# A change to a kernel

A Trainium2 kernel in raw Bass. Each change is traced through the code before it is run; then its result is given, and at the end why.

## The inputs

From the reference program:

~~~python
D_MODEL = 1024
BATCH = 1
SEQ = 256
DEPTH = 2
GRID_W = 64
CTX_LEN = 256
HEAD_DIM = 64
ROPE_BASE = 10000.0
NORM_EPS = 1e-6
GN_EPS = 1e-5
NEG_INF = -1e30
NA_HEADS = D_MODEL // HEAD_DIM // 2
NA_ROWS = 8
NA_COLS = 16
RET_HEADS = D_MODEL // HEAD_DIM // 2
RET_CHUNK = 128
W_A = NA_HEADS * HEAD_DIM
W_B = RET_HEADS * HEAD_DIM
AB_SPLITS = (W_A, 2 * W_A, 3 * W_A, 3 * W_A + W_B, 3 * W_A + 2 * W_B, 3 * W_A + 3 * W_B)
AB_IN = 3 * W_A + 4 * W_B
AB_OUT = W_A + W_B
SWA_Q_HEADS = D_MODEL // HEAD_DIM
SWA_KV_HEADS = 4
SWA_WINDOW = 128
SWA_Q_W = SWA_Q_HEADS * HEAD_DIM
SWA_KV_W = SWA_KV_HEADS * HEAD_DIM
SWA_IN = SWA_Q_W + 2 * SWA_KV_W
SWA_OUT = SWA_Q_W
PEER_HEADS = 8
PEER_KEYS = 128
PEER_EXPERTS = PEER_KEYS * PEER_KEYS
PEER_TOPK = 16
PEER_QDIM = 256
PEER_BLOCK = 128
kernel_name = 'hybrid_na_retention_swa_peer'
_drawn_inputs = setup_inputs
def setup_inputs(seed: int = 0) -> dict:
    key = jax.random.key(seed)
    ks = jax.random.split(key, 24)
    f32 = jnp.float32
    n_even = (DEPTH + 1) // 2
    n_odd = DEPTH // 2
    nrm = lambda k, shape, s: jax.random.normal(k, shape, f32) * s
    base_decay = jnp.log(-jnp.log1p(-jnp.power(2.0, -5.0 - jnp.arange(RET_HEADS, dtype=f32))))
    return {
        'x': nrm(ks[0], (BATCH, SEQ, D_MODEL), 1.0),
        'c': nrm(ks[1], (BATCH, D_MODEL), 1.0),
        'ctx': nrm(ks[2], (BATCH, CTX_LEN, D_MODEL), 1.0),
        'c_ctx': nrm(ks[3], (D_MODEL,), 1.0),
        'mod_w': nrm(ks[4], (DEPTH, D_MODEL, 6 * D_MODEL), D_MODEL ** -0.5),
        'mod_b': nrm(ks[5], (DEPTH, 6 * D_MODEL), 0.02),
        'norm1_g': 1.0 + nrm(ks[6], (DEPTH, D_MODEL), 0.02),
        'norm2_g': 1.0 + nrm(ks[7], (DEPTH, D_MODEL), 0.02),
        'ab_w_in': nrm(ks[8], (n_even, D_MODEL, AB_IN), D_MODEL ** -0.5),
        'ab_w_out': nrm(ks[9], (n_even, AB_OUT, D_MODEL), AB_OUT ** -0.5),
        'na_q_norm': 1.0 + nrm(ks[10], (n_even, HEAD_DIM), 0.02),
        'na_k_norm': 1.0 + nrm(ks[11], (n_even, HEAD_DIM), 0.02),
        'na_rpb': nrm(ks[12], (n_even, NA_HEADS, 2 * NA_ROWS - 1, 2 * NA_COLS - 1), 0.1),
        'ret_log_decay': base_decay[None, None, :] + nrm(ks[13], (n_even, 2, RET_HEADS), 0.05),
        'swa_w_in': nrm(ks[14], (n_odd, D_MODEL, SWA_IN), D_MODEL ** -0.5),
        'swa_w_out': nrm(ks[15], (n_odd, SWA_OUT, D_MODEL), SWA_OUT ** -0.5),
        'swa_q_norm': 1.0 + nrm(ks[16], (n_odd, HEAD_DIM), 0.02),
        'swa_k_norm': 1.0 + nrm(ks[17], (n_odd, HEAD_DIM), 0.02),
        'swa_sink': nrm(ks[18], (n_odd, SWA_Q_HEADS), 0.5),
        'peer_w_q': nrm(ks[19], (DEPTH, D_MODEL, PEER_HEADS * PEER_QDIM), D_MODEL ** -0.5),
        'peer_sub_keys': nrm(ks[20], (DEPTH, PEER_HEADS, 2, PEER_KEYS, PEER_QDIM // 2), (PEER_QDIM // 2) ** -0.5),
        'peer_u': nrm(ks[21], (DEPTH, PEER_EXPERTS, D_MODEL), D_MODEL ** -0.5),
        'peer_v': nrm(ks[22], (DEPTH, PEER_EXPERTS, D_MODEL), 0.5),
    }
def setup_inputs(seed=0):
    import zlib
    import numpy as np
    out = dict(_drawn_inputs(seed))
    spreads = {}
    factors = {'na_q_norm': 5.492,
     'na_k_norm': 4.765,
     'na_rpb': 3.386,
     'swa_q_norm': 8.0,
     'swa_k_norm': 8.0,
     'swa_sink': 8.0}
    for name, (base, spread) in spreads.items():
        noise = np.random.default_rng([zlib.crc32(name.encode()), seed]).standard_normal(out[name].shape)
        drawn = base * np.exp(spread * noise) if base else spread * noise
        out[name] = __import__('jax').numpy.asarray(drawn.astype(out[name].dtype))
    for name, factor in factors.items():
        out[name] = (out[name] * factor).astype(out[name].dtype)
    return out
~~~

## The kernel

This version passes the check below. Parts that the changes do not touch are left out, as marked.

~~~python
from contextlib import ExitStack
import numpy as np
import concourse.bass as bass
from concourse import mybir
ALU = mybir.AluOpType
ACT = mybir.ActivationFunctionType
AX = mybir.AxisListType.X
F32 = mybir.dt.float32
U32 = mybir.dt.uint32
P = 128
D = 1024
KC = D // P
TOK = 256
NT = 2 * TOK // P
HD = 64
# ... lines 16 to 19 left out
LOWEST = -3.4e38
HEADS0 = 8
HEADS1, KV1 = 16, 4
BLK = 512
# ... lines 24 to 39 stand in the diff
    tok = np.arange(TOK)
    nf = HD // 4
    inv = np.power(10000.0, -np.arange(nf) / nf)
    ang = np.concatenate([(tok // GRID_W)[:, None] * inv, (tok % GRID_W)[:, None] * inv], axis=1)
    rope = np.concatenate([np.cos(ang), -np.sin(ang), np.sin(ang)], axis=1)
    t[:, T_ROPE:T_DIST] = rope.reshape(2, P, 96).transpose(1, 0, 2).reshape(P, 192)
    i, j = np.arange(TOK)[None, :], np.arange(TOK)[:, None]
# ... lines 47 to 53 stand in the diff
    kr = min(NA_ROWS, rows)
    t = np.arange(TOK)
    r, c = t // GRID_W, t % GRID_W
    r0 = np.clip(r - kr // 2, 0, rows - kr)
    c0 = np.clip(c - NA_COLS // 2, 0, GRID_W - NA_COLS)
# ... lines 59 to 69 left out
def backbone(nc, a, out):
    with ExitStack() as ctx:
        def sb(name, shape, dt=F32):
            return ctx.enter_context(nc.sbuf_tensor(name, shape, dt))
        def sem(name):
            return ctx.enter_context(nc.semaphore(name))
        PASS = [(0, [2, 3]), (0, [0, 1]), (1, [0]), (1, [1])]
# ... lines 77 to 79 left out
        for l, tl in NORM:
# ... lines 81 to 91 left out
        ITEMS, I_OF = [], []
        for l, tl in PASS:
# ... lines 94 to 97 left out
        T_OF = np.cumsum([0] + [len(tl) for _, tl in PASS]).tolist()
# ... lines 99 to 105 left out
        X = sb("resid", [P, NT, D])
        W = sb("wring", [P, NW, 2048])
        G2 = sb("g2_rows", [P, 2, D])
        TB = sb("table", [P, T_END])
        VC = sb("vec_cols", [P, P])
        MC = [sb(f"mod_cols{l}", [P, 48, 2]) for l in range(2)]
        SC = sb("silu_c", [P, 2, KC])
        gains = sb("gains", [P, 4, HD])
# ... lines 114 to 125 stand in the diff
        EZ = sb("exp_sum", [P, 3, NR])
        ri = sb("route_idx", [P, 3, TOPK], U32)
# ... lines 128 to 141 stand in the diff
        KA = view(2048, 4096, "p (w c n) -> p w c n", w=2, c=4)
        VA = view(6144, 4096, "p (w t n) -> p w t n", w=2, t=NT)
        SK = view(0, 2048, "p (h n) -> p h n", h=16)
# ... lines 145 to 147 left out
        O = view(10240, 2048, "p (t n) -> p t n", t=2)
        XN = O
        HT = view(12288, 2048, "p (k n) -> p k n", k=KC)
        M0 = 14336
        SQ = view(M0, 1024, "p (b n) -> p b n", b=2)
        QN = view(M0 + 1024, 1024, "p (b n) -> p b n", b=2)
        T1, T2 = AR[:, M0 + 2048:M0 + 2560], AR[:, M0 + 2560:M0 + 3072]
        PB = view(M0, 1024, "p (b n) -> p b n", b=2)
        PT = view(M0 + 1024, 1024, "p (b k n) -> p b k n", b=2, k=4)
        NB = view(M0 + 3072, 1024, "p (b t n) -> p b t n", b=2, t=2)
# ... lines 158 to 170 left out
        QTB = view(M0, 512, "p (b n) -> p b n", b=2)
        ld_tab, ld_x, ld_row, ld_g = sem("ld_tab"), sem("ld_x"), sem("ld_row"), sem("ld_g")
        setup_t, setup_sc, dv = sem("setup_t"), sem("setup_sc"), sem("dve_chain")
        lg_e, lg_done = sem("lg_e"), sem("lg_done")
        w_in = [sem(f"w_in{i}") for i in range(NW)]
        mod_mm, mod_row, mod_tr, mc_done = sem("mod_mm"), sem("mod_row"), sem("mod_tr"), sem("mc_done")
        row_mm, row_ev = sem("row_mm"), sem("row_ev")
        n_ms, n_rt, n_rs = sem("n_ms"), sem("n_rt"), sem("n_rs")
        n1_xn, n1_tr, n1_ev = sem("n1_xn"), sem("n1_tr"), sem("n1_ev")
        pr_half, pr_mm, pr_free, pr_sq, pr_ms = sem("pr_half"), sem("pr_mm"), sem("pr_free"), sem("pr_sq"), sem("pr_ms")
        pr_rt, pr_qn, pr_tr, pr_ev, pr_gate = sem("pr_rt"), sem("pr_qn"), sem("pr_tr"), sem("pr_ev"), sem("pr_gate")
        at_s, at_max, at_exp, at_tr = sem("at_s"), sem("at_max"), sem("at_exp"), sem("at_tr")
        at_pT, at_pv, at_o = sem("at_pT"), sem("at_pv"), sem("at_o")
        nb_in = [sem(f"nb_in{i}") for i in range(2)]
        rt_arg, rt_exp, rt_dc, rt_s = sem("rt_arg"), sem("rt_exp"), sem("rt_dc"), sem("rt_s")
        rt_m, rt_pv, rt_var, rt_sd, rt_o = sem("rt_m"), sem("rt_pv"), sem("rt_var"), sem("rt_sd"), sem("rt_o")
        op_tr, op_ev, op_half, op_mm, op_x = sem("op_tr"), sem("op_ev"), sem("op_half"), sem("op_mm"), sem("op_x")
        sk_in, n2_h, n2_tr, n2_ev = sem("sk_in"), sem("n2_h"), sem("n2_tr"), sem("n2_ev")
        pq_mm, pq_ev, ps_mm, tp_done = sem("pq_mm"), sem("pq_ev"), sem("ps_mm"), sem("tp_done")
        routed, exps_done = sem("routed"), sem("exps_done")
# ... lines 191 to 197 stand in the diff
                blocks.append(((kind, n, b, half), kind, l, b, split, half, freed[half]))
        for n in range(4):
# ... lines 200 to 205 left out
        def out_groups(p):
            nt, o0 = len(PASS[p][1]), 2 * T_OF[p]
# ... lines 208 to 228 left out
        def c_norm(j):
            return [2.0] + [0.5 * len(NORM[j][1])] * 4
        def c_proj(j):
            u0, u1 = U_OF[j]
            return [7.2] * (u1 - u0) + [0.5] * 2
# ... lines 234 to 238 left out
        def c_out(p):
            nt = len(PASS[p][1])
# ... lines 241 to 247 stand in the diff
                for s in spread(costs, first, last):
                    out[s] = out.get(s, 0) + 1
            return out
        S1 = TOPK * 8
# ... lines 252 to 258 stand in the diff
                  4: table_of((c_prep(2)[READY[2]:], 4 * S1 + 1, 4 * S1 + 13), (c3, 4 * S1 + 13, 4 * S1 + 6 * TOPK + 8))}
        def chain(*steps):
            for s in steps:
                yield from s
        def beside(main, other):
            for _ in main:
# ... lines 265 to 268 left out
        def ready(p, steps):
            for _ in range(READY[p]):
                next(steps)
            return steps
# ... lines 273 to 278 stand in the diff
            sp.dma_start(TB[:, :], a["table"]).then_inc(ld_tab, 16)
            sm = W[:, 2, :]
# ... lines 281 to 287 left out
            for n, (_, kind, l, b, split, half, _) in enumerate(blocks):
# ... lines 289 to 297 left out
                cols = 512 if split == "K" else 256
                sp.dma_start(W[:, n % NW, :].rearrange("p (k n) -> p k n", n=cols),
                             w.rearrange("(k p) n -> p k n", p=P)).then_inc(w_in[n % NW], 16)
            sp.wait_ge(tile_added, len(TILE))
            sp.dma_start(out.rearrange("b (t p) d -> p (b t) d", p=P), X[:, 0:2, :]).then_inc(st_out, 16)
# ... lines 303 to 327 stand in the diff
                return nc.tensor.transpose(dst, src, ident[0:n, 0:n])
            def ada(l, blocks_of_ada):
                for b in blocks_of_ada:
                    if l == 0 and b >= 5:
                        pe.wait_ge(mod_row, b)
                    for half in range(2):
                        w = w_wait(pe, ("mod", l, b, half)).rearrange("p (k n) -> p k n", n=256)
                        for k in range(KC):
                            mm = nc.tensor.matmul(MP(l, b)[:, half * 256:(half + 1) * 256], SC[:, :, k], w[:, k, :],
                                                  start=k == 0, stop=k == KC - 1)
                        mm.then_inc(mod_mm, 1)
# ... lines 339 to 343 left out
            def mod_turn(l, b):
# ... lines 345 to 347 left out
                for jj in range(4):
                    j = 4 * b + jj
                    mm = turn(MT(l)[:, 2 * j:2 * j + 2], MR(l, b)[:, jj * P:(jj + 1) * P], 2)
                mm.then_inc(mod_tr, 1)
            def row(p, which):
# ... lines 353 to 357 left out
                for k in range(KC):
                    mm = nc.tensor.matmul(PS[:, 4 + k // 4, (k % 4) * P:(k % 4 + 1) * P],
# ... lines 360 to 492 left out
            def outp(p):
# ... lines 494 to 500 left out
                for n in range(2 * nt):
                    t, q = tl[n // 2], n % 2
                    if n >= 2:
                        pe.wait_ge(op_ev, 2 * t0 + n - 1)
                    for c in range(4):
                        mm = turn(PS[:, 2 + n % 2, c * P:(c + 1) * P], O[:, t % 2, (4 * q + c) * P:(4 * q + c + 1) * P])
                    mm.then_inc(op_tr, 1)
                    yield
                pe.wait_ge(op_ev, 2 * (t0 + nt))
                for u in range(2 * nt):
                    b, t = u // nt, tl[u % nt]
                    if u >= 2:
                        pe.wait_ge(op_x, 2 * t0 + u - 1)
                    for half in range(2):
                        w = w_wait(pe, ("out", p, b, half)).rearrange("p (k n) -> p k n", n=512)
                        for k in range(4):
                            mm = nc.tensor.matmul(PS[:, u % 2, :], HT[:, 4 * half + k, (t % 2) * P:(t % 2 + 1) * P], w[:, k, :],
                                                  start=half + k == 0, stop=half + k == 4)
                        mm.then_inc((op_half, op_mm)[half], 1)
                    yield
            def prep(p):
                l, tl = PASS[p]
                nt, t0 = len(tl), T_OF[p]
                for which in ("g2", "A2", "sh2"):
                    if (p, which) in ROW:
                        row(p, which)
# ... lines 527 to 542 stand in the diff
                    if hp < 16:
                        n = 16 * p + hp
                        w = w_wait(pe, ("wq", p, hp // 4, hp % 4 // 2)).rearrange("p (k n) -> p k n", n=256)
                        if hp >= 2:
                            pe.wait_ge(pq_ev, n - 1)
                        for k in range(KC):
                            mm = nc.tensor.matmul(PS[:, hp % 2, 0:nt * P], w[:, k, (hp % 2) * P:(hp % 2 + 1) * P],
                                                  HT[:, k, lo:lo + nt * P], start=k == 0, stop=k == KC - 1)
                        mm.then_inc(pq_mm, 1)
                    if hp >= 1:
# ... lines 553 to 556 left out
                        for e in range(nt):
                            mm = nc.tensor.matmul(PS[:, 2 + m % 2, e * P:(e + 1) * P], QTB[:, m % 2, e * P:(e + 1) * P],
                                                  SK[:, m, :], start=True, stop=True)
                        mm.then_inc(ps_mm, 1)
                    yield
            def gathers(T0, T1_, steps):
# ... lines 563 to 578 stand in the diff
            pe.wait_ge(ld_row, 80)
            turn(PS[:, 6, 0:P], W[:, 2, 0:P]).then_inc(setup_t, 1)
            turn(PS[:, 7, 0:16], W[0:16, 2, P:2 * P], 16).then_inc(setup_t, 1)
            pe.wait_ge(setup_sc, 1)
            for _ in chain(ada(0, range(4)), norm1(0), proj(0), beside(chain(attn(0), ret(0)), ada(0, range(4, 12))), outp(0)):
# ... lines 584 to 592 left out
        def _(act):
# ... lines 594 to 617 left out
            def proj(j):
                u0, u1 = U_OF[j]
                for u in range(u0, u1 + 2):
# ... lines 621 to 635 left out
                    if m >= u0 and UNITS[m][3] in TURNED:
# ... lines 637 to 645 left out
                        nc.scalar.activation(dst, PS[:, 2 + n % 2, :].rearrange("p (c n) -> p c n", c=4), ACT.Copy,
                                             scale=HD ** -0.5 if kind in ("q", "rq") else 1.0).then_inc(pr_ev, 1)
                    yield
            def attn(p):
# ... lines 650 to 654 left out
                if l == 0:
                    nc.scalar.activation(O[:, :, 512:1024], O[:, :, 512:1024], ACT.Silu).then_inc(pr_gate, 1)
# ... lines 657 to 660 left out
                for i in range(i0, i1 + 2):
                    if i < i1:
                        _, h, t = ITEMS[i]
                        nk = TOK if t >= 2 else 2 * TOK
                        act.wait_ge(at_max, i + 1)
                        if i - 2 >= i0:
                            act.wait_ge(at_tr, i - 1)
# ... lines 668 to 676 stand in the diff
                act.wait_ge(lg_done, 1)
                for h in range(HEADS0 + 1):
                    if h < HEADS0:
                        act.wait_ge(rt_arg, HEADS0 * p + h + 1)
                        if p == 0:
                            if h >= 2:
                                act.wait_ge(rt_m, h - 1)
                            nc.scalar.activation(DC[:, h % 2, :], DT[:, 0, :], ACT.Exp).then_inc(rt_exp, 1)
                        else:
# ... lines 686 to 689 left out
                            nc.scalar.activation(DT[:, 1, :], dist, ACT.Exp, scale=LG[:, 1, 8 + h:9 + h],
                                                 bias=LG[:, 2, 8 + h:9 + h]).then_inc(rt_exp, 1)
# ... lines 692 to 695 left out
            def outp(p):
                l, tl = PASS[p]
                nt, t0 = len(tl), T_OF[p]
                yield
                for n in range(2 * nt):
                    t, q = tl[n // 2], n % 2
                    act.wait_ge(op_tr, 2 * t0 + n + 1)
                    if n == 0 and p < 3:
                        act.dma_start(SK, a["subk"][l]).then_inc(sk_in, 16)
                    nc.scalar.activation(HT[:, 4 * q:4 * q + 4, (t % 2) * P:(t % 2 + 1) * P],
                                         PS[:, 2 + n % 2, :].rearrange("p (c n) -> p c n", c=4), ACT.Copy).then_inc(op_ev, 1)
# ... lines 707 to 709 left out
            def prep(p):
                l, tl = PASS[p]
                nt, t0 = len(tl), T_OF[p]
                for _ in range(3):
# ... lines 714 to 724 stand in the diff
                        act.wait_ge(pq_mm, 16 * p + hp + 1)
                        if hp >= 2:
                            act.wait_ge(ps_mm, 16 * p + hp - 1)
                        nc.scalar.activation(QTB[:, hp % 2, 0:nt * P], PS[:, hp % 2, 0:nt * P], ACT.Copy).then_inc(pq_ev, 1)
                    yield
# ... lines 730 to 758 stand in the diff
            for n, name in enumerate(["na_q_norm", "na_k_norm", "swa_q_norm", "swa_k_norm"]):
                act.dma_start(gains[:, n, :], a[name].broadcast_to([P, HD])).then_inc(ld_g, 16)
            act.dma_start(LG[:, 3, :], a["ret_log_decay"].rearrange("a b c -> a (b c)").broadcast_to([P, 16])).then_inc(ld_g, 16)
            act.dma_start(sink[:, 0, :], a["swa_sink"].broadcast_to([P, HEADS1])).then_inc(ld_g, 16)
# ... lines 763 to 765 left out
            nc.scalar.activation(LG[:, 0, :], LG[:, 3, :], ACT.Exp).then_inc(lg_e, 1)
# ... lines 767 to 777 left out
        def _(v):
            count = [0]
            def link(ins):
                count[0] += 1
                ins.then_inc(dv, 1)
                v.wait_ge(dv, count[0])
            def rms(which, n, tl, junk):
                for t in tl:
                    ins = nc.vector.tensor_tensor_reduce(junk(t), X[:, t, :], X[:, t, :], 1.0, 0.0, ALU.mult, ALU.add,
# ... lines 787 to 857 left out
            def part_b(u):
# ... lines 859 to 900 left out
                if kind == "q":
                    nc.vector.tensor_tensor(qn, T1, T2, ALU.add).then_inc(pr_qn, 1)
                    return
                q4 = qn.rearrange("p (h e d) -> p h e d", e=2, d=HD)
                for e in range(2):
                    if t < 2:
                        ins = nc.vector.tensor_tensor(q4[:, :, e, :], heads(T1[:, 0:256]), heads(T2[:, 0:256]), ALU.add)
                    else:
                        ins = nc.vector.tensor_copy(q4[:, :, e, :], heads(base))
                ins.then_inc(pr_qn, 1)
# ... lines 911 to 918 left out
            def attn(p):
                i0, i1 = I_OF[p]
                l = PASS[p][0]
                for i in range(i0, i1 + 2):
                    if i < i1:
# ... lines 924 to 933 stand in the diff
                        nk = TOK if ITEMS[m][2] >= 2 else 2 * TOK
                        v.wait_ge(at_tr, m + 1)
                        if m >= 2:
                            v.wait_ge(at_pv, m - 1)
                        nc.vector.tensor_copy(PT[:, m % 2, 0:nk // P, :], PS[:, 2 + m % 2, 0:nk].rearrange("p (k n) -> p k n", n=P))\
                          .then_inc(at_pT, 1)
                    if i - 2 >= i0:
                        m = i - 2
# ... lines 942 to 950 stand in the diff
                dist = TB[:, T_DIST:T_DIST + 2 * TOK]
                n = HEADS0 * p + h
# ... lines 953 to 956 left out
                nc.vector.tensor_tensor(DT[:, 0, :], DT[:, 0, :], DT[:, 1, :], ALU.add).then_inc(rt_arg, 1)
            def ret(p):
# ... lines 959 to 962 left out
                for h in range(HEADS0 + 1):
                    if h < HEADS0:
# ... lines 965 to 971 left out
                        for w in range(per):
                            v.wait_ge(rt_s, RET[p] + per * h + w + 1)
                            nc.vector.tensor_tensor(ST[:, h % 2, w, :], PS[:, 2 * (h % 2) + w, :],
                                                    DC[:, h % 2 if p == 0 else w, :], ALU.mult).then_inc(rt_m, 1)
# ... lines 976 to 997 left out
            def outp(p):
# ... lines 999 to 1006 left out
                for u in range(2 * nt):
# ... lines 1008 to 1011 left out
                    nc.vector.tensor_tensor(xs, xs, YT[:, u % 2, :], ALU.add).then_inc(op_x, 1)
                    v.wait_ge(op_x, 2 * t0 + u + 1)
                    yield
            def prep(p):
                l, tl = PASS[p]
                nt, t0 = len(tl), T_OF[p]
                if (p, "g2") in ROW:
                    if p == 2:
                        v.wait_ge(tile_added, 2)
# ... lines 1021 to 1027 left out
                if t0 + nt > 3:
                    v.wait_ge(u_dot, S1 * (t0 + nt - 3))
                rms("n2", p, tl, lambda t: H2[:, (t0 + tl.index(t)) % 3, :])
                for e, t in enumerate(tl):
                    h2 = H2[:, (t0 + e) % 3, :]
                    link(nc.vector.scalar_tensor_tensor(out=h2, in0=X[:, t, :], scalar=st[:, 3, t:t + 1],
                                                        in1=ROWS2[:, 0, :], op0=ALU.mult, op1=ALU.mult))
# ... lines 1035 to 1048 stand in the diff
                        for s, tv, ti, sp_ in todo:
                            nc.vector.max_index(ti[:, 0:8], tv[:, 0:8], s)
                            ins = nc.vector.match_replace(sp_, tv[:, 0:8], s, LOWEST)
                        link(ins)
                        for s, tv, ti, sp_ in todo:
                            ins = nc.vector.max(tv[:, 8:16], sp_)
                        link(ins)
                        for s, tv, ti, sp_ in todo:
                            ins = nc.vector.max_index(ti[:, 8:16], tv[:, 8:16], sp_)
                        ins.then_inc(tp_done, 1)
                        v.wait_ge(tp_done, 16 * p + m + 1)
                    yield
            def route(g):
                T, h = divmod(g, 8)
                vals, idx = TOPV[:, T % 3, 2 * h:2 * h + 2, :], TOPI[:, T % 3, 2 * h:2 * h + 2, :]
                best = BEST[:, g % NR, :]
                if g >= 1:
# ... lines 1066 to 1072 stand in the diff
                                             vals[:, 1, :].unsqueeze(1).broadcast_to([P, TOPK, TOPK]), ALU.add))
                link(nc.vector.max(best[:, 0:8], rc[:, 0, :]))
                nc.vector.tensor_scalar(EZ[:, 0, g % NR:g % NR + 1], best[:, 0:1], -1.0, None, ALU.mult)
                nc.vector.max_index(ri[:, 0, 0:8], best[:, 0:8], rc[:, 0, :])
                link(nc.vector.match_replace(rc[:, 1, :], best[:, 0:8], rc[:, 0, :], LOWEST))
                link(nc.vector.max(best[:, 8:16], rc[:, 1, :]))
                link(nc.vector.max_index(ri[:, 0, 8:16], best[:, 8:16], rc[:, 1, :]))
                nc.vector.tensor_single_scalar(ri[:, 1, :], ri[:, 0, :], 4, ALU.logical_shift_right)
                link(nc.vector.tensor_single_scalar(ri[:, 2, :], ri[:, 0, :], TOPK - 1, ALU.bitwise_and))
                link(nc.vector.tensor_copy(rf[:, 2:4, :], ri[:, 1:3, :]))
# ... lines 1083 to 1089 stand in the diff
                    ins = nc.vector.tensor_tensor(oh, oh, rf[:, p, :].unsqueeze(1).broadcast_to([P, TOPK, TOPK]), ALU.mult)
                link(ins)
# ... lines 1092 to 1112 stand in the diff
                v.wait_ge(tile_added, T + 1)
            def gathers(T0, T1_, steps):
                route(8 * T0)
                route(8 * T0 + 1)
                for slot in range(S1 * T0, S1 * T1_ + LAG):
                    steps_at(T0, slot, steps)
                    if slot % TOPK == 1 and S1 * T0 + TOPK < slot <= S1 * T1_ + 1:
                        weigh(slot // TOPK - 1)
                    if slot % S1 == LAG and slot - S1 >= S1 * T0 and slot < S1 * T1_:
                        add_tile(slot // S1 - 1)
# ... lines 1123 to 1132 stand in the diff
                            route(g + 2)
                assert next(steps, "end") == "end"
                add_tile(T1_ - 1)
# ... lines 1136 to 1141 left out
            nc.vector.tensor_scalar(sink[:, 1, :], sink[:, 0, :], -1.0, None, ALU.mult).then_inc(lg_done, 1)
# ... lines 1143 to 1183 left out
~~~

## The check

Each version is built for the chip and then run in the instruction-level simulator with its race detector on. The run must end, and the outputs must be finite and agree with the reference within bounds. A version can fail by a data race, a semaphore race, a deadlock, NaN or inf, wrong values, a read of memory that it has not written, or a refusal by the build. The simulator fills memory that was never written with NaN and refuses most reads of bytes that still belong to an earlier tile. The race detector takes semaphore waits and drains, with what follows from them, as order. Queue order serves between TensorE's matmuls and transposes, except in the row-tile case below; on another engine it does not order a compute instruction's write after an earlier compute instruction's read, whatever the distance. It also counts as data races, when nothing orders them, two engines on one PSUM bank and 32-partition quadrant, reads included; two matmuls from different row tiles of one tiling mode into one bank and quadrant; and two Pool instructions in which different Q7 cores both read or both write the same 16 partitions, the cores being counted from each operand's start partition. A wait on an engine's compute instruction covers its earlier compute instructions. Most reads of SBUF or PSUM bytes last written under another tensor's name are refused, padding included.

## Change 1, to the kernel above

~~~diff
--- before.py
+++ after.py
@@ -24,16 +24,18 @@
 NW = 3
 PH = 8
 TOPK = 16
-NU = 8
-NV = 4
+NU = 6
+NV = 6
 NR = 4
-LAG = TOPK + 4
+PAIR = 2 * TOPK
+LAG = PAIR + 4
 T_ID = 0
 T_ROPE = T_ID + P
 T_DIST = T_ROPE + 2 * 96
 T_MASK = T_DIST + 2 * TOK
 T_IOTA = T_MASK + 2 * TOK
-T_END = T_IOTA + TOPK
+T_PERM = T_IOTA + TOPK
+T_END = T_PERM + P
 def constant_table():
     t = np.zeros((P, T_END), np.float32)
     t[:, T_ID:T_ID + P] = np.eye(P)
@@ -47,7 +49,9 @@
     t[:, T_DIST:T_MASK] = (i - j).reshape(2, P, TOK).transpose(1, 0, 2).reshape(P, 2 * TOK)
     out = np.abs(i - j) > WINDOW
     t[:, T_MASK:T_IOTA] = np.where(out, NEG, 0.0).reshape(2, P, TOK).transpose(1, 0, 2).reshape(P, 2 * TOK)
-    t[:, T_IOTA:] = np.arange(TOPK)
+    t[:, T_IOTA:T_PERM] = np.arange(TOPK)
+    n = np.arange(P)
+    t[8 * (n // 32) + 32 * (n // 8 % 4) + n % 8, T_PERM + n] = 1.0
     return t
 def bias_places():
     rows = TOK // GRID_W
@@ -114,12 +118,11 @@
         LG = sb("log_gamma", [P, 4, 16])
         sink = sb("sink", [P, 2, HEADS1])
         st = sb("stats", [P, 4, NT])
-        sums = sb("sums", [P, 5, len(ITEMS)])
+        sums = sb("sums", [P, 3, 16])
         gst = sb("gn_stats", [P, 4, 2, 8])
         nst = sb("unit_stats", [P, 2, 3, 8])
         TOPV = sb("top_vals", [P, 3, 16, TOPK])
         TOPI = sb("top_idx", [P, 3, 16, TOPK], U32)
-        spare = sb("spare", [P, 2, P])
         IDX = sb("idx", [P, NR, TOPK], U32)
         BEST = sb("best", [P, NR, TOPK])
         EXPS = sb("exps", [P, NR, TOPK])
@@ -128,14 +131,16 @@
         rf = sb("route_idx_f", [P, 4, TOPK])
         rc = sb("route_cand", [P, 2, TOPK * TOPK])
         av_ = sb("act_w", [P, 3, 2, TOPK])
-        diag = sb("diag", [P, NV, P])
-        TMP = sb("tmp", [P, 512])
+        spread_w = sb("spread_w", [P, 2, 1024 + 32])
+        w_turned = sb("w_turned", [P, 2, PAIR])
+        idx_turned = sb("idx_turned", [P, 3, PAIR], U32)
         UB = sb("u_rows", [P, NU, D])
         VB = sb("v_rows", [P, NV, D])
         H2 = sb("h2", [P, 3, D])
         AR = sb("arena", [P, 18432])
         PS = ctx.enter_context(nc.psum_tensor("ps", [P, 8, 512], F32))
         ident = TB[:, T_ID:T_ID + P]
+        perm = TB[:, T_PERM:T_END]
         def view(a0, n, pattern, **k):
             return AR[:, a0:a0 + n].rearrange(pattern, **k)
         QA = view(0, 2048, "p (w c n) -> p w c n", w=2, c=4)
@@ -191,7 +196,8 @@
         u_in = [sem(f"u_in{i}") for i in range(NU)]
         v_in = [sem(f"v_in{i}") for i in range(NV)]
         u_dot, act_done, w_ready = sem("u_dot"), sem("gelu_done"), sem("w_ready")
-        dg_ready, v_used, tile_added, st_out = sem("diag_ready"), sem("v_used"), sem("tile_added"), sem("st_out")
+        sw_zero, sw_ready, idx_t = sem("sw_zero"), sem("sw_ready"), sem("idx_turned")
+        v_used, tile_added, st_out = sem("v_used"), sem("tile_added"), sem("st_out")
         blocks = []
         def group(kind, l, n, b, split, freed):
             for half in range(2):
@@ -241,7 +247,7 @@
             return [1.8] + [0.5] * (2 * nt) + [6.8] * (2 * nt)
         def c_prep(p):
             nt = len(PASS[p][1])
-            return [1.8] * 3 + [2.5] + [0.5] * (2 * nt) + [1.95 * nt] * 16 + [0.5]
+            return [1.8] * 3 + [2.5] + [0.5] * (4 * nt) + [1.95 * nt] * 16 + [0.5]
         def table_of(*parts):
             out = {}
             for costs, first, last in parts:
@@ -252,7 +258,7 @@
         c1 = c_norm(1) + c_proj(1) + c_attn(1) + c_ret(1) + c_out(1) + c_prep(1)
         c3 = c_attn(3) + c_out(3) + c_prep(3)
         WINDOWS = [(0, 4), (4, 6)]
-        READY = [3 + 1 + 2 * len(tl) + 5 for _, tl in PASS]
+        READY = [3 + 1 + 4 * len(tl) + 5 for _, tl in PASS]
         BESIDE = {0: table_of((c_prep(0)[READY[0]:], 1, 19), (c1, 19, 14 * TOPK + 8),
                               ([3.4] * 24 + [1.0], 2 * S1, 3 * S1), (c_norm(2) + c_proj(2), 3 * S1, 3 * S1 + 24),
                               (c_norm(3) + c_proj(3), 3 * S1 + 26, 4 * S1 - 10)),
@@ -273,6 +279,9 @@
         def steps_at(T0, slot, steps):
             for _ in range(BESIDE[T0].get(slot, 0)):
                 next(steps)
+        def unit_col(s):
+            i = s % PAIR
+            return 8 * (i % 4) + i // 4
         block = ctx.enter_context(nc.Block())
         @block.sync
         def _(sp):
@@ -303,25 +312,29 @@
             sp.wait_ge(st_out, 16)
         @block.gpsimd
         def _(pool):
-            def gather(table, g, j, ring, nring, landed):
+            def gather(table, index, ring, n, landed):
                 nc.gpsimd.indirect_dma_start(
-                    out=ring[:, j % nring, :], out_offset=None, in_=table,
-                    in_offset=bass.IndirectOffsetOnAxis(ap=IDX[:, g % NR, j:j + 1], axis=0))\
-                    .then_inc(landed[j % nring], 16)
+                    out=ring[:, n, :], out_offset=None, in_=table,
+                    in_offset=bass.IndirectOffsetOnAxis(ap=index, axis=0)).then_inc(landed[n], 16)
+            nc.gpsimd.memset(spread_w[:, :, :], 0.0).then_inc(sw_zero, 1)
             for T0, T1_ in WINDOWS:
                 l = TILE[T0][0]
                 for slot in range(S1 * T0, S1 * T1_ + LAG):
                     if slot < S1 * T1_:
-                        if slot % TOPK == 0:
-                            pool.wait_ge(routed, slot // TOPK + 1)
+                        g, j = divmod(slot, TOPK)
+                        if j == 0:
+                            pool.wait_ge(routed, g + 1)
                         if slot >= NU:
                             pool.wait_ge(u_dot, slot - NU + 1)
-                        gather(a[f"peer_u{l}"], slot // TOPK, slot % TOPK, UB, NU, u_in)
+                        gather(a[f"peer_u{l}"], IDX[:, g % NR, j:j + 1], UB, slot % NU, u_in)
                     s = slot - LAG
                     if s >= S1 * T0:
-                        if s >= NV:
-                            pool.wait_ge(v_used, s - NV + 1)
-                        gather(a[f"peer_v{l}"], s // TOPK, s % TOPK, VB, NV, v_in)
+                        if s % PAIR == 0:
+                            pool.wait_ge(idx_t, s // PAIR + 1)
+                        if s >= NV and s % 2 == 0:
+                            pool.wait_ge(v_used, (s - NV) // 2 + 1)
+                        c = unit_col(s)
+                        gather(a[f"peer_v{l}"], idx_turned[:, s // PAIR % 3, c:c + 1], VB, s % NV, v_in)
         @block.tensor
         def _(pe):
             def turn(dst, src, n=P):
@@ -527,16 +540,20 @@
                     yield
                 yield
                 pe.wait_ge(op_x, 2 * (t0 + nt))
-                for n in range(2 * nt):
-                    t, q = t0 + n // 2, n % 2
+                for n in range(4 * nt):
+                    t, q = t0 + n // 4, n // 2 % 2
                     pe.wait_ge(n2_h, t + 1)
                     if n >= 2:
-                        pe.wait_ge(n2_ev, 2 * t0 + n - 1)
-                    for c in range(4):
-                        mm = turn(PS[:, 2 + n % 2, c * P:(c + 1) * P], H2[:, t % 3, (4 * q + c) * P:(4 * q + c + 1) * P])
+                        pe.wait_ge(n2_ev, 4 * t0 + n - 1)
+                    if n % 2 == 0:
+                        for c in range(4):
+                            mm = nc.tensor.matmul(PS[:, 2 + n % 2, c * P:(c + 1) * P],
+                                                  H2[:, t % 3, (4 * q + c) * P:(4 * q + c + 1) * P], perm, start=True, stop=True)
+                    else:
+                        mm = nc.tensor.matmul(PS[:, 2 + n % 2, :], perm, H2[:, t % 3, q * 512:(q + 1) * 512], start=True, stop=True)
                     mm.then_inc(n2_tr, 1)
                     yield
-                pe.wait_ge(n2_ev, 2 * (t0 + nt))
+                pe.wait_ge(n2_ev, 4 * (t0 + nt))
                 pe.wait_ge(sk_in, 16 * min(p + 1, 3))
                 lo = (tl[0] % 2) * P
                 for hp in range(17):
@@ -563,16 +580,21 @@
                 for slot in range(S1 * T0, S1 * T1_ + LAG):
                     steps_at(T0, slot, steps)
                     s = slot - LAG
-                    if s < S1 * T0:
+                    if s < S1 * T0 or s % 2 == 0:
                         continue
-                    if s % S1 == 0 and s:
+                    if s % S1 == 1 and s > 1:
                         pe.wait_ge(tile_added, s // S1)
-                    j = s % TOPK
-                    pe.wait_ge(v_in[j % NV], 16 * (s // NV + 1))
-                    pe.wait_ge(dg_ready, s + 1)
+                    if s % PAIR == 1:
+                        pe.wait_ge(sw_ready, s // PAIR + 1)
+                    for x in (s - 1, s):
+                        pe.wait_ge(v_in[x % NV], 16 * (x // NV + 1))
                     for e in range(2):
-                        mm = nc.tensor.matmul(PS[:, 6 + e, :], diag[:, j % NV, :], VB[:, j % NV, e * 512:(e + 1) * 512],
-                                              start=s % S1 == 0, stop=s % S1 == S1 - 1, skip_group_check=True)
+                        for x in (s - 1, s):
+                            c = unit_col(x)
+                            q = c // 8
+                            mm = nc.tensor.matmul(PS[32 * q:32 * q + 32, 6 + e, :], spread_w[:, s // PAIR % 2, 32 * c:32 * c + 32],
+                                                  VB[:, x % NV, e * 512:(e + 1) * 512], start=x % S1 < 4, stop=x % S1 >= S1 - 4,
+                                                  skip_group_check=True)
                     mm.then_inc(v_used, 1)
                 assert next(steps, "end") == "end"
             pe.wait_ge(ld_tab, 16)
@@ -668,9 +690,9 @@
                         if p == 1 and t == 0 and 1 <= h < HEADS0 - 1:
                             load_bias(h + 1)
                         if l == 1:
-                            nc.scalar.activation(sums[:, 2, i:i + 1], sink[:, 0, h:h + 1], ACT.Exp, bias=sums[:, 1, i:i + 1])
-                        nc.scalar.activation(PB[:, i % 2, 0:nk], PS[:, i % 2, 0:nk], ACT.Exp, bias=sums[:, 1, i:i + 1],
-                                             accum_out=sums[:, 0, i:i + 1]).then_inc(at_exp, 1)
+                            nc.scalar.activation(sums[:, 2, i % 16:i % 16 + 1], sink[:, 0, h:h + 1], ACT.Exp, bias=sums[:, 1, i % 16:i % 16 + 1])
+                        nc.scalar.activation(PB[:, i % 2, 0:nk], PS[:, i % 2, 0:nk], ACT.Exp, bias=sums[:, 1, i % 16:i % 16 + 1],
+                                             accum_out=sums[:, 0, i % 16:i % 16 + 1]).then_inc(at_exp, 1)
                     yield
             def ret(p):
                 dist = TB[:, T_DIST:T_DIST + 2 * TOK]
@@ -714,11 +736,16 @@
                     yield
                 root("n2", p, tl)
                 yield
-                for n in range(2 * nt):
-                    t, q = tl[n // 2], n % 2
-                    act.wait_ge(n2_tr, 2 * t0 + n + 1)
-                    nc.scalar.activation(HT[:, 4 * q:4 * q + 4, (t % 2) * P:(t % 2 + 1) * P],
-                                         PS[:, 2 + n % 2, :].rearrange("p (c n) -> p c n", c=4), ACT.Copy).then_inc(n2_ev, 1)
+                for n in range(4 * nt):
+                    e, q = n // 4, n // 2 % 2
+                    t = tl[e]
+                    act.wait_ge(n2_tr, 4 * t0 + n + 1)
+                    if n % 2 == 0:
+                        nc.scalar.activation(HT[:, 4 * q:4 * q + 4, (t % 2) * P:(t % 2 + 1) * P],
+                                             PS[:, 2 + n % 2, :].rearrange("p (c n) -> p c n", c=4), ACT.Copy).then_inc(n2_ev, 1)
+                    else:
+                        nc.scalar.activation(H2[:, (t0 + e) % 3, q * 512:(q + 1) * 512], PS[:, 2 + n % 2, :], ACT.Copy)\
+                          .then_inc(n2_ev, 1)
                     yield
                 for hp in range(17):
                     if hp < 16:
@@ -730,29 +757,33 @@
             def exps(g):
                 act.wait_ge(routed, g + 1)
                 if g >= NR:
-                    act.wait_ge(w_ready, g - NR + 1)
+                    act.wait_ge(w_ready, (g - NR) // 2 + 1)
                 nc.scalar.activation(EXPS[:, g % NR, :], BEST[:, g % NR, :], ACT.Exp, bias=EZ[:, 0, g % NR:g % NR + 1],
                                      accum_out=EZ[:, 1, g % NR:g % NR + 1]).then_inc(exps_done, 1)
+            def spread_out(b):
+                act.wait_ge(w_ready, b + 1)
+                if b == 0:
+                    act.wait_ge(sw_zero, 1)
+                if b >= 2:
+                    act.wait_ge(v_used, (b - 1) * PAIR // 2)
+                for k in range(4):
+                    into = spread_w[32 * k:32 * k + 32, b % 2, 8 * k:8 * k + 1024].rearrange("p (q x) -> p q x", q=4)[:, :, 0:232:33]
+                    ins = nc.scalar.activation(into, w_turned[32 * k:32 * k + 32, b % 2, :].rearrange("p (q r) -> p q r", q=4), ACT.Copy)
+                ins.then_inc(sw_ready, 1)
             def gathers(T0, T1_, steps):
                 exps(8 * T0)
                 exps(8 * T0 + 1)
                 for slot in range(S1 * T0, S1 * T1_ + LAG):
-                    s = slot - LAG
                     if slot % TOPK == 0 and S1 * T0 < slot <= S1 * T1_:
                         g = slot // TOPK - 1
                         act.wait_ge(u_dot, slot)
                         nc.scalar.activation(av_[:, 1, g % 2, :], av_[:, 0, g % 2, :], ACT.Gelu).then_inc(act_done, 1)
-                    g, j = divmod(s, TOPK)
                     steps_at(T0, slot, steps)
-                    if s < S1 * T0:
-                        continue
-                    if j == 0:
-                        act.wait_ge(w_ready, g + 1)
-                    if s >= NV:
-                        act.wait_ge(v_used, s - NV + 1)
-                    nc.scalar.activation(diag[:, j % NV, :], ident, ACT.Copy, scale=av_[:, 2, g % 2, j:j + 1]).then_inc(dg_ready, 1)
-                    if j == TOPK - 1 and g + 2 < 8 * T1_:
-                        exps(g + 2)
+                    if slot % PAIR == 2 and slot > S1 * T0 + PAIR:
+                        spread_out(slot // PAIR - 1)
+                    g = slot // TOPK + 1
+                    if slot % TOPK == 4 and 8 * T0 + 2 <= g < 8 * T1_:
+                        exps(g)
                 assert next(steps, "end") == "end"
             act.dma_start(X[:, 0:2, :], a["x"].rearrange("b (t p) d -> p (b t) d", p=P)).then_inc(ld_x, 16)
             act.dma_start(X[:, 2:4, :], a["ctx"].rearrange("b (t p) d -> p (b t) d", p=P)).then_inc(ld_x, 16)
@@ -924,10 +955,10 @@
                         _, h, t = ITEMS[i]
                         nk = TOK if t >= 2 else 2 * TOK
                         v.wait_ge(at_s, i + 1)
-                        ins = nc.vector.tensor_reduce(sums[:, 1, i:i + 1], PS[:, i % 2, 0:nk], AX, ALU.max, negate=True)
+                        ins = nc.vector.tensor_reduce(sums[:, 1, i % 16:i % 16 + 1], PS[:, i % 2, 0:nk], AX, ALU.max, negate=True)
                         if l == 1:
                             link(ins)
-                            ins = nc.vector.tensor_tensor(sums[:, 1, i:i + 1], sums[:, 1, i:i + 1], sink[:, 1, h:h + 1], ALU.min)
+                            ins = nc.vector.tensor_tensor(sums[:, 1, i % 16:i % 16 + 1], sums[:, 1, i % 16:i % 16 + 1], sink[:, 1, h:h + 1], ALU.min)
                         ins.then_inc(at_max, 1)
                     if i0 <= i - 1 < i1:
                         m = i - 1
@@ -942,9 +973,9 @@
                         _, h, t = ITEMS[m]
                         v.wait_ge(at_pv, m + 1)
                         if l == 1:
-                            link(nc.vector.tensor_tensor(sums[:, 3, m:m + 1], sums[:, 0, m:m + 1], sums[:, 2, m:m + 1], ALU.add))
-                        link(nc.vector.reciprocal(sums[:, 4, m:m + 1], sums[:, 3 if l else 0, m:m + 1]))
-                        nc.vector.tensor_scalar(O[:, t % 2, h * HD:(h + 1) * HD], PS[:, 4 + m % 2, 0:HD], sums[:, 4, m:m + 1],
+                            link(nc.vector.tensor_tensor(sums[:, 0, m % 16:m % 16 + 1], sums[:, 0, m % 16:m % 16 + 1], sums[:, 2, m % 16:m % 16 + 1], ALU.add))
+                        link(nc.vector.reciprocal(sums[:, 2, m % 16:m % 16 + 1], sums[:, 0, m % 16:m % 16 + 1]))
+                        nc.vector.tensor_scalar(O[:, t % 2, h * HD:(h + 1) * HD], PS[:, 4 + m % 2, 0:HD], sums[:, 2, m % 16:m % 16 + 1],
                                                 None, ALU.mult).then_inc(at_o, 1)
                     yield
             def decay_arg(p, h):
@@ -1035,14 +1066,14 @@
                     nc.vector.tensor_tensor(h2, h2, ROWS2[:, 1, :], ALU.add).then_inc(n2_h, 1)
                 v.wait_ge(n2_h, t0 + nt)
                 yield
-                for n in range(2 * nt):
+                for n in range(4 * nt):
                     yield
                 for hp in range(17):
                     if hp >= 1:
                         m = hp - 1
                         v.wait_ge(ps_mm, 16 * p + m + 1)
                         todo = [(PS[:, 2 + m % 2, e * P:(e + 1) * P], TOPV[:, (t0 + e) % 3, m, :], TOPI[:, (t0 + e) % 3, m, :],
-                                 spare[:, e, :]) for e in range(nt)]
+                                 rc[:, e, 0:P]) for e in range(nt)]
                         for s, tv, ti, sp_ in todo:
                             ins = nc.vector.max(tv[:, 0:8], s)
                         link(ins)
@@ -1066,7 +1097,6 @@
                     v.wait_ge(routed, g)
                 if g >= NR:
                     v.wait_ge(exps_done, g - NR + 1)
-                    v.wait_ge(v_used, TOPK * (g - NR + 1))
                 nc.vector.tensor_copy(rf[:, 0:2, :], idx)
                 cand = rc[:, 0, :].rearrange("p (i j) -> p i j", j=TOPK)
                 link(nc.vector.tensor_tensor(cand, vals[:, 0, :].unsqueeze(2).broadcast_to([P, TOPK, TOPK]),
@@ -1083,7 +1113,7 @@
                 for p in range(2):
                     oh = rc[:, p, :].rearrange("p (s k) -> p s k", k=TOPK)
                     ins = nc.vector.tensor_tensor(oh, rf[:, 2 + p, :].unsqueeze(2).broadcast_to([P, TOPK, TOPK]),
-                                                  TB[:, T_IOTA:T_END].unsqueeze(1).broadcast_to([P, TOPK, TOPK]), ALU.is_equal)
+                                                  TB[:, T_IOTA:T_PERM].unsqueeze(1).broadcast_to([P, TOPK, TOPK]), ALU.is_equal)
                 link(ins)
                 for p in range(2):
                     oh = rc[:, p, :].rearrange("p (s k) -> p s k", k=TOPK)
@@ -1092,21 +1122,33 @@
                 link(nc.vector.tensor_reduce(rf[:, 2:4, :], rc[:, :, :].rearrange("p b (s k) -> p b s k", k=TOPK), AX, ALU.add))
                 nc.vector.scalar_tensor_tensor(out=IDX[:, g % NR, :], in0=rf[:, 2, :], scalar=float(P), in1=rf[:, 3, :],
                                                op0=ALU.mult, op1=ALU.add).then_inc(routed, 1)
+                if g % 2:
+                    b = g // 2
+                    v.wait_ge(routed, g + 1)
+                    if b >= 3:
+                        v.wait_ge(v_used, (b - 2) * PAIR // 2)
+                    nc.vector.transpose(idx_turned[:, b % 3, :], IDX[:, g % NR - 1:g % NR + 1, :].rearrange("p a n -> p (a n)"))\
+                      .then_inc(idx_t, 1)
             def weigh(g):
                 v.wait_ge(exps_done, g + 1)
                 link(nc.vector.reciprocal(EZ[:, 2, g % NR:g % NR + 1], EZ[:, 1, g % NR:g % NR + 1]))
                 v.wait_ge(act_done, g + 1)
-                if g >= 2:
-                    v.wait_ge(dg_ready, TOPK * (g - 1))
-                nc.vector.scalar_tensor_tensor(out=av_[:, 2, g % 2, :], in0=av_[:, 1, g % 2, :], scalar=EZ[:, 2, g % NR:g % NR + 1],
-                                               in1=EXPS[:, g % NR, :], op0=ALU.mult, op1=ALU.mult).then_inc(w_ready, 1)
+                ins = nc.vector.scalar_tensor_tensor(out=av_[:, 2, g % 2, :], in0=av_[:, 1, g % 2, :],
+                                                     scalar=EZ[:, 2, g % NR:g % NR + 1], in1=EXPS[:, g % NR, :],
+                                                     op0=ALU.mult, op1=ALU.mult)
+                if g % 2:
+                    link(ins)
+                    b = g // 2
+                    if b >= 2:
+                        v.wait_ge(sw_ready, b - 1)
+                    nc.vector.transpose(w_turned[:, b % 2, :], av_[:, 2, :, :].rearrange("p a n -> p (a n)")).then_inc(w_ready, 1)
             def add_tile(T):
                 t = TILE[T][1]
-                v.wait_ge(v_used, S1 * (T + 1))
+                v.wait_ge(v_used, S1 * (T + 1) // 2)
                 for e in range(2):
                     cols = slice(e * 512, (e + 1) * 512)
-                    link(nc.vector.tensor_tensor(TMP[:, :], PS[:, 6 + e, :], G2[:, (0, 0, 1, 1, 0, 0)[T], cols], ALU.mult))
-                    ins = nc.vector.tensor_tensor(X[:, t, cols], X[:, t, cols], TMP[:, :], ALU.add)
+                    link(nc.vector.tensor_tensor(PS[:, 6 + e, :], PS[:, 6 + e, :], G2[:, (0, 0, 1, 1, 0, 0)[T], cols], ALU.mult))
+                    ins = nc.vector.tensor_tensor(X[:, t, cols], X[:, t, cols], PS[:, 6 + e, :], ALU.add)
                     if e == 0:
                         link(ins)
                 ins.then_inc(tile_added, 1)
@@ -1123,10 +1165,12 @@
                     if slot >= S1 * T1_:
                         continue
                     g, j = divmod(slot, TOPK)
-                    v.wait_ge(u_in[j % NU], 16 * (slot // NU + 1))
+                    if slot % S1 == 0:
+                        v.wait_ge(n2_ev, 4 * (slot // S1 + 1))
+                    v.wait_ge(u_in[slot % NU], 16 * (slot // NU + 1))
                     if j == 0 and g >= 2:
                         v.wait_ge(act_done, g - 1)
-                    nc.vector.tensor_tensor_reduce(UB[:, j % NU, :], UB[:, j % NU, :], H2[:, g // 8 % 3, :], 1.0, 0.0,
+                    nc.vector.tensor_tensor_reduce(UB[:, slot % NU, :], UB[:, slot % NU, :], H2[:, g // 8 % 3, :], 1.0, 0.0,
                                                    ALU.mult, ALU.add, av_[:, 0, g % 2, j:j + 1]).then_inc(u_dot, 1)
                     if j == TOPK - 1:
                         if g + 2 < 8 * T1_:
~~~

### Trace

1. Hunks in order.
 - Constants: `NU` 8→6, `NV` 4→6, `LAG` 20→36, table gains `T_PERM`.
 - SBUF: `sums` shrinks to a ring of 16; `spare`, `diag`, `TMP` go; `spread_w`, `w_turned`, `idx_turned` come.
 - Semaphores: `dg_ready` goes; `sw_zero`, `sw_ready`, `idx_t` come; `v_used` counts pairs.
 - Schedule: `c_prep` and `READY` take 4*nt steps. The `BESIDE` ranges are unchanged.
 - Pool: memset, V gathers through `idx_turned`.
 - PE: permuted prep, V matmuls of 32 columns in banks 6 and 7.
 - ACT: H2 rewritten, `spread_out`, `exps` moved.
 - DVE: attention sums ring, `rc` as scratch, two transposes, in-place PSUM in `add_tile`, a wait on `n2_ev`.

2. Does it fit? Bytes per partition: resid 16384, wring 24576, g2 8192, table 1488*4=5952, vec_cols 512, mod_cols 768, silu 64, gains 1024, LG 256, sink 128, st 64, sums 192, gst 256, nst 192, TOPV and TOPI 6144, IDX/BEST/EXPS 768, EZ 48, ri 192, rf 256, rc 2048, av_ 384, spread_w 8448, w_turned 256, idx_turned 384, UB and VB 49152, H2 12288, arena 73728. The sum is 212656. The Trainium skill's SBUF page leaves about 208 KiB. It fits, by about 150 bytes.

3. Is the permutation right? A Vector transpose works in 32×32 blocks (the Trainium skill's VectorE page), so partition 32k+i, column c of `idx_turned` is token 32k+c, slot i. `spread_out` writes position 8k+256q+33r = 32(8q+r)+8k+r, so c=8q+r sends token 32k+8q+r to output partition 32q+8k+r. `T_PERM` swaps the same k and q and is its own inverse. Both prep matmuls apply it, so H2 and HT share the routed order and the output returns to real order. The last position is 24+768+231=1023, inside 1056, and `0:232:33` gives 8 columns.

4. PSUM groups: q = x%4, so x%128 in 0..3 starts each quadrant once in each bank, and 124..127 stop. The Trainium skill's PSUM page clears bits per bank and written quadrant, so no quadrant disturbs another. All matmuls use 128 rows, hence one row tile. Output starts 0/32/64/96 are column tiles.

5. H2 rewrite: ACT writes columns of half q after `n2_tr` of n=2q+1; both PE reads of that half precede. Bank reuse: n waits `n2_ev` 4*t0+n-1, the evacuation of n-2. The u-dot reads H2 after `n2_ev` 4(T+1). These are ordered.

6. V ring: s=6 waits `v_used` 1, which covers s=0 and 1; s=126 waits 61, which covers 120 and 121. `idx_turned` for b=3 waits `v_used` 16, pair 0 finished. `IDX` is rewritten two groups after DVE's own u_in waits, and links cover the transpose's read. Ordered.

7. Weights: weigh(1) at DVE slot 33 raises `w_ready` to 1; spread_out(0) sits at ACT slot 34; PE needs `sw_ready` 1 at slot 37. For b=2, spread_out waits `v_used` 16, pair 0. `w_turned` b=2 waits `sw_ready` 1. exps(4) at slot 52 waits `w_ready` 1. The last, b=15, comes at slot 514, before the window ends at 548. Removed `dg_ready` waits: `av_[:, 2]` is now read only by DVE, and the linked reciprocal covers that. The Gelu write of `av_[:, 1]` is covered by the later `u_dot`.

8. `sums` ring: a reuse comes 16 items later, behind `at_max` and `at_pv`. `rc` as scratch is written after a link and left after `tp_done`. In `add_tile` each instruction has one PSUM input and fp32 output, linked. All legal.

9. Step counts: prep yields 3+1+4nt+17 on PE, ACT and DVE, as `c_prep` has. READY keeps m=0..3, enough for two routes. c1 ends at slot 232, before route(16) at 239.

10. Does the larger LAG move `add_tile` past a consumer? `if slot % S1 == LAG` puts add_tile(0) at 164, add_tile(1) at 292 and add_tile(2) at 3*128+36 = 420; it was 404. PE needs `tile_added` 1 at s=129, slot 165: fine. norm(2) starts at 384, after 292, so the context tiles are complete.

11. norm(3) and proj(3) are spread over `3 * S1 + 26` to `4 * S1 - 10`, slots 410 to 502. The list `NORM` is left out. PASS makes TILE[2] token tile 0 and TILE[3] token tile 1 of layer 0, and add_tile(3) comes only after the window. Layer 1's norm at this place can therefore use at most token tile 0, beside the context tiles that norm(2) most plausibly took. The old order had add_tile(2) at 404, six slots before 410. The new one has 420, and in each DVE slot `steps_at` comes before `add_tile`.

12. When does norm(3) read X? Its costs are [2.0] and four of 0.5, followed by projection units at 7.2. With three units the total is about 26.6 over 92 slots, so even if the first step is placed after its cost it falls at about slot 417. The body of `spread` is not shown. The sum of squares on X[:, 0, :] thus precedes DVE's own add of PEER tile 2 at 420.

13. What follows depends on unseen norm lines. `add_tile` ends with its own `v.wait_ge(tile_added, T + 1)`, the style that lets later DVE reads go without a wait. With no wait in norm, DVE reads X lacking the layer-0 PEER output and layer 1 normalises stale rows for token tile 0. With a `tile_added` wait of 3 in norm on DVE, the add stands behind that wait and the kernel hangs. An ACT read of X would be a third form, unordered with the add unless waits stand between them.

14. Forecast: steps 2 to 9 close. The likely fault is the shifted `LAG` against the fixed start `3 * S1 + 26`. It is fixed by program order, hence the same on every schedule. On the printed lines it is finite but stale data, so wrong values come first, with a hang the next possibility. A pass requires norm(3) to touch no tile completed by add_tile(2); the riskiest access would then be the quadrant matmul on `spread_w`, closed by `pe.wait_ge(sw_ready, s // PAIR + 1)`.

Verdict before the run: it gives wrong values (chance of passing: 27 in 100).

### Result

The version deadlocked.

~~~text
DeadlockException: Deadlock detected!
simulate(): machine quiescent with 6 timeline(s) still parked — deadlock:
  Core 0: ACT waits for DVE, DVE waits for ACT.
  Core 0: ACT is stuck at I-12922 (EventSemaphore, just before kernel.py:771): w_ready (Sem181) is 16 and must be >= 17. DVE I-17873 (StreamTranspose, kernel.py:1144) would add 1, but comes 478 instructions after I-17093, where DVE is stuck; 7 more instructions would add to it.
  Core 0: DVE is stuck at I-17093 (Reciprocal, kernel.py:823): n_rt (Sem119) is 6 and must be >= 7. ACT I-12928 (Activation, kernel.py:621) would add 1, but comes 6 instructions after I-12922, where ACT is stuck; 2 more instructions would add to it.
  Core 0: SP is stuck at I-279 (DMACopy, kernel.py:308): pr_half (Sem124) is 33 and must be >= 34. PE I-10200 (Matmult, kernel.py:406) would add 1, but comes 14 instructions after I-10181, where PE is stuck; 2 more instructions would add to it.
  Core 0: PE is stuck at I-10181 (EventSemaphore, just before kernel.py:341): n1_xn (Sem121) is 7 and must be >= 8. ACT I-12930 (Activation, kernel.py:636) would add 1, but comes 7 instructions after I-12922, where ACT is stuck.
  Core 0: PL is stuck at I-4218 (EventSemaphore, just before kernel.py:316): routed (Sem165) is 32 and must be >= 33. DVE I-17475 (TensorScalarPtr, kernel.py:1123) would add 1, but comes 216 instructions after I-17093, where DVE is stuck; 15 more instructions would add to it.
~~~

## Trying a fix

ACT waits for `w_ready` 17 while it is 16. Window (0, 4) has `S1 * T1_` = 512, so 16 pairs, b = 0..15. Its ACT loop runs to slot 547 because `LAG` is now 36. The new test `slot % PAIR == 2 and slot > S1 * T0 + PAIR` has no upper bound: it holds at 514 (b = 15) and again at 546 (b = 16). The group pair 16 is weighed only in the second window, and DVE is held before that at `n_rt` 7, which ACT gives 6 instructions later. Slot 802 would likewise call b = 24. A repair must bound the call to the window's own pairs. The larger `LAG` also moved `add_tile(2)` to 420, behind the fixed start `3 * S1 + 26` = 410, as steps 10 to 12 found; that start has to follow `LAG`.

~~~diff
--- before.py
+++ after.py
@@ -262,5 +262,5 @@
         BESIDE = {0: table_of((c_prep(0)[READY[0]:], 1, 19), (c1, 19, 14 * TOPK + 8),
                               ([3.4] * 24 + [1.0], 2 * S1, 3 * S1), (c_norm(2) + c_proj(2), 3 * S1, 3 * S1 + 24),
-                              (c_norm(3) + c_proj(3), 3 * S1 + 26, 4 * S1 - 10)),
+                              (c_norm(3) + c_proj(3), 3 * S1 + LAG + 6, 4 * S1 - 10)),
                   4: table_of((c_prep(2)[READY[2]:], 4 * S1 + 1, 4 * S1 + 13), (c3, 4 * S1 + 13, 4 * S1 + 6 * TOPK + 8))}
         def chain(*steps):
@@ -780,5 +780,5 @@
                         nc.scalar.activation(av_[:, 1, g % 2, :], av_[:, 0, g % 2, :], ACT.Gelu).then_inc(act_done, 1)
                     steps_at(T0, slot, steps)
-                    if slot % PAIR == 2 and slot > S1 * T0 + PAIR:
+                    if slot % PAIR == 2 and S1 * T0 + PAIR < slot <= S1 * T1_ + 2:
                         spread_out(slot // PAIR - 1)
                     g = slot // TOPK + 1
~~~

The last calls become b = 15 at slot 514 and b = 23 at slot 770, and b = 16 is made once, at 546 of the second window. The norm now starts at 426, six slots after `add_tile(2)`, as before the change. Its steps get 76 slots instead of 92; `spread` is not printed, but likely only places them closer. No space is added. The second window has not run yet, so a race in the layer 1 attention ring could still show. Chance of passing: 82 in 100.

The patched version passed the check.

The pass confirms that bounding `spread_out` removes the hang. The check compares outputs, but no run tested the `3 * S1 + LAG + 6` hunk alone, so stale rows remain unproven: `norm` and `spread` are left out, and that hunk rests partly on them. The patch cures the hang and adds no wait. It gives up sixteen slots of norm(3)'s range and no part of the change. It was not run on a chip.

## Why change 1 failed

The deciding rule is the code's own arithmetic: a call in a slot loop is made at each slot that meets its condition, the tail included. Before the change ACT took `s = slot - LAG`, which stayed below `S1 * T1_`, so each `act.wait_ge(w_ready, g + 1)` in that loop named a group of its own window. A chip would hang too: the Trainium skill's page on debugging hangs names unsatisfiable semaphore waits as a cause.

The trace in hindsight. Step 7 went wrong: "The last, b=15, comes at slot 514, before the window ends at 548." It assumed that the last useful call was the last call.

Steps 10 to 14 followed another place. Their slots for `add_tile` and for the start of norm(3)'s range are right. Step 14 went wrong in "steps 2 to 9 close", since step 7 did not, and its forecast of wrong values first was wrong too: the run ended in a hang. Step 13's alternative of a hang inside norm(3) does not fit the message, since `w_ready` reached 16 and so DVE had passed those slots. The stuck norm is likely the one after the window.

Stale rows for token tile 0 remain likely as a second fault in the failing version, but its run ended before any comparison of outputs. The patched version opens norm(3)'s range at slot 426, after `add_tile(2)` at 420, so its pass does not show whether the old start would have failed.

To carry over. When a change alters the range of a slot loop or the condition of a call in it, list every slot that meets the condition, the tail after the last useful call included, and check that each call's wait can be met by work that does not itself wait for something behind that call. Also compare fixed slot numbers with events that move with the lag.
